# A change to a kernel

A Trainium2 kernel in Tile. Each change is traced through the code before it is run; then its result is given, and at the end why.

## The inputs

From the reference program:

~~~python
D_MODEL = 1024
BATCH = 1
SEQ = 1024
DEPTH = 1
HD = 64
QBLK = 128
A_GROUPS = 3
A_HEADS = 8
A_PATTERNS = ((128, 1), (512, 4), (2048, 16))
A_QKV_W = A_GROUPS * A_HEADS * HD
BRANCH_W = A_HEADS * HD
B_HEADS = 8
B_KV = 2
NSA_CMP_BLK = 32
NSA_CMP_STRIDE = 16
NSA_CMP_HIDDEN = 256
NSA_SEL_BLK = 64
NSA_N_SEL = 16
NSA_WINDOW = 512
C_HEADS = 8
C_KV = 2
C_WINDOW = 128
N_BRANCH = 3
DEEPNORM_ALPHA = (2 * DEPTH) ** 0.25
DEEPNORM_BETA = (8 * DEPTH) ** -0.25
LN_EPS = 1e-5
NEG = -1e30
FORCE_SCORE = 1e4
ATTN_SCALE = HD ** -0.5
IN_WIDTHS = (A_QKV_W, A_QKV_W, A_QKV_W, BRANCH_W,
             B_HEADS * HD, B_KV * HD, B_KV * HD, B_KV * HD, B_KV * HD, B_KV * HD, B_KV * HD,
             BRANCH_W, B_HEADS * 3,
             C_HEADS * HD, C_KV * HD, C_KV * HD, BRANCH_W,
             N_BRANCH * D_MODEL)
IN_COLS = sum(IN_WIDTHS)
kernel_name = "hybrid_dilated_nsa_swa_gated_deepnorm"
_drawn_inputs = setup_inputs
def setup_inputs(seed: int = 0) -> dict:
    key = jax.random.key(seed)
    ks = jax.random.split(key, 11)
    x = jax.random.normal(ks[0], (BATCH, SEQ, D_MODEL), jnp.float32)
    w_in = jax.random.normal(ks[1], (DEPTH, D_MODEL, IN_COLS), jnp.float32) * D_MODEL ** -0.5
    b_in = 0.02 * jax.random.normal(ks[2], (DEPTH, IN_COLS), jnp.float32)
    w_cmp1 = jax.random.normal(ks[3], (DEPTH, 2, NSA_CMP_BLK * HD, NSA_CMP_HIDDEN), jnp.float32) * (NSA_CMP_BLK * HD) ** -0.5
    w_cmp2 = jax.random.normal(ks[4], (DEPTH, 2, NSA_CMP_HIDDEN, HD), jnp.float32) * NSA_CMP_HIDDEN ** -0.5
    cmp_pos = 0.02 * jax.random.normal(ks[5], (DEPTH, 2, NSA_CMP_BLK, HD), jnp.float32)
    sinks = 0.5 * jax.random.normal(ks[6], (DEPTH, C_HEADS), jnp.float32)
    w_branch = jax.random.normal(ks[7], (DEPTH, N_BRANCH, BRANCH_W, D_MODEL), jnp.float32) * (BRANCH_W ** -0.5 * DEEPNORM_BETA)
    w_out = jax.random.normal(ks[8], (DEPTH, D_MODEL, D_MODEL), jnp.float32) * (D_MODEL ** -0.5 * DEEPNORM_BETA)
    ln_g = 1.0 + 0.02 * jax.random.normal(ks[9], (DEPTH, D_MODEL), jnp.float32)
    ln_b = 0.02 * jax.random.normal(ks[10], (DEPTH, D_MODEL), jnp.float32)
    return {"x": x, "w_in": w_in, "b_in": b_in, "w_cmp1": w_cmp1, "w_cmp2": w_cmp2,
            "cmp_pos": cmp_pos, "sinks": sinks, "w_branch": w_branch, "w_out": w_out,
            "ln_g": ln_g, "ln_b": ln_b}
def setup_inputs(seed=0):
    import zlib
    import numpy as np
    out = dict(_drawn_inputs(seed))
    spreads = {}
    factors = {'b_in': 8.0, 'cmp_pos': 64.0, 'sinks': 23.617, 'ln_g': 8.107, 'ln_b': 8.315}
    for name, (base, spread) in spreads.items():
        noise = np.random.default_rng([zlib.crc32(name.encode()), seed]).standard_normal(out[name].shape)
        drawn = base * np.exp(spread * noise) if base else spread * noise
        out[name] = __import__('jax').numpy.asarray(drawn.astype(out[name].dtype))
    for name, factor in factors.items():
        out[name] = (out[name] * factor).astype(out[name].dtype)
    return out
~~~

## The kernel

This version passes the check below. Parts that the changes do not touch are left out, as marked.

~~~python
from contextlib import ExitStack
import numpy as np
import concourse.bass as bass
import concourse.tile as tile
from concourse import mybir
from concourse._compat import with_exitstack
F32 = mybir.dt.float32
F32R = mybir.dt.float32r
AF = mybir.ActivationFunctionType
OP = mybir.AluOpType
PSUM = bass.MemoryType.PSUM
P = 128
S = 1024
D = 1024
KT = 8
NB = 8
BIG = 1.0e30
INIT = 3.0e38
ALPHA = 2.0 ** 0.25
EPS = 1e-5
SEL_W, CMP_W = 1024, 120
TILES = {}
_n = 0
for _p in range(4):
    for _g in range(3):
        for _x in "qkv":
            TILES["a" + _x, _p, _g] = _n
            _n += 1
    TILES["ag", _p] = _n
    _n += 1
for _x in ("bck", "bcv", "bsk", "bsv", "bwk", "bwv", "ck", "cv"):
    TILES[_x] = _n
    _n += 1
for _p in range(4):
    for _x in ("bq", "bg", "cq", "cg"):
        TILES[_x, _p] = _n
        _n += 1
for _b in range(3):
    for _d in range(8):
        TILES["mg", _b, _d] = _n
        _n += 1
NT = _n
def _columns():
    w = [1536, 1536, 1536, 512, 512, 128, 128, 128, 128, 128, 128, 512, 24, 512, 128, 128, 512, 3072]
    names = ["aq", "ak", "av", "ag", "bq", "bck", "bcv", "bsk", "bsv", "bwk", "bwv", "bg", "bgate",
             "cq", "ck", "cv", "cg", "mg"]
    at = dict(zip(names, np.concatenate([[0], np.cumsum(w)[:-1]])))
    cols = np.zeros((NT, P), np.int64)
    i = np.arange(P)
    for key, n in TILES.items():
        if isinstance(key, str):
            cols[n] = at[key] + i
        elif key[0] in ("aq", "ak", "av"):
            cols[n] = at[key[0]] + 512 * key[2] + 128 * key[1] + i
        elif key[0] == "ag":
            cols[n] = at["ag"] + 128 * key[1] + i
        elif key[0] == "mg":
            cols[n] = at["mg"] + 1024 * key[1] + 128 * key[2] + i
        else:
            cols[n] = at[key[0]] + np.where(i < 64, 64 * key[1] + i, 64 * (key[1] + 4) + i - 64)
    return cols, at["bgate"] + np.arange(24)
def _constants():
    f = np.float32
    p = np.arange(P)[:, None]
    u = np.arange(SEL_W)[None, :]
    d = p + 896 - u
    sel = np.where(d >= 0, d, BIG).astype(f)
    v = np.arange(P)[None, :]
    far = np.where(v > p, p + 512 - v, BIG).astype(f)
    u = np.arange(CMP_W)[None, :]
    d = p - 16 * (u - 56) - 31
    cmp_ = np.where(d >= 0, d, BIG).astype(f)
    i, r = p % 32, p // 32
    v = np.arange(256)[None, :]
    d = i + 224 - v
    g1 = np.where((d >= 0) & (d <= 128), 4 * d, BIG).astype(f)
    g2 = np.where((d >= 0) & (d <= 512) & (d % 4 == 0), 4 * d, BIG).astype(f)
    d = 4 * i + r + 128 - v
    g0 = np.where((d >= 0) & (d <= 128), d, BIG).astype(f)
    d = p + 128 - v
    c = np.where((d >= 0) & (d <= 127), d, BIG).astype(f)
    ident = np.eye(P, dtype=f)
    rows = (p >= 31).astype(f)
    return np.concatenate([ident, rows, sel, far, cmp_, g1, g2, g0, c], axis=1)
C_ID, C_ROW, C_SEL = 0, 128, 129
C_A = C_SEL + SEL_W + P + CMP_W
C_C = C_A + 768
B_STRIP = SEL_W + P + CMP_W
NG, NH, NE, NPS = 22, 33, 4, 4
LAG_MID, LAG_BACK = 3.5, 2.0
NWOP = 9
C1, C2 = 2, 4
AHEAD, AHEAD_LAST, Y_FIRST = 2, 2, "b"
A_BR = dict(by_tile=1, wide=True)
C_BR = dict(by_tile=1)
NPR = 3
C_FIRST, B_FIRST = (2, 0), (5, 3)
A_FILL = {(0, 0): 3, (0, 1): 1, (0, 2): 2, (0, 3): 3, (0, 4): 3, (0, 5): 1, (0, 6): 1, (0, 7): 2, (3, 5): 1, (3, 7): 1}
A_FILL.update({(1 + i // 8, i % 8): 1 for i in range(14)})
NFIRST = 3
T_FILL = ((0, 1), (1, 1), (1, 1), (1, 2))
ORDER = {"c": ((0, 1, 2, 3), (4, 5, 6, 7)), "b": ((0, 1, 2, 3), (6, 7, 4, 5))}
@with_exitstack
def trunk(ctx: ExitStack, tc: tile.TileContext, xt, x, w, wg, bt, bv, bg, w1, w2, pos, sinks, wbr, wout,
          lng, lnb, const, out):
    nc = tc.nc
    a_slope = [float(2.0 ** (-8.0 * (i + 1) / 24)) for i in range(24)]
    b_slope = [float(2.0 ** -(i + 1)) for i in range(8)]
    cpool = ctx.enter_context(tc.tile_pool(name="cpool", bufs=1))
    dpsum = tc.tile_pool(name="psum", bufs=8, space=PSUM)
    psum = dpsum.__enter__()
    dram = ctx.enter_context(tc.tile_pool(name="dram", bufs=1, space=bass.MemoryType.DRAM))
    ident = cpool.tile([P, P], F32, name="ident")
    btile = cpool.tile([P, NT], F32, name="btile")
    sink = cpool.tile([P, 8], F32, name="sink")
    nsink = cpool.tile([P, 8], F32, name="nsink")
    gts = cpool.tile([P, 8, 24], F32, name="gts")
    rowm = cpool.tile([P, 1], F32, name="rowm")
    ydram, ystored = {}, {}
    hdram = {}
    def load(dst, src):
        nc.sync.dma_start(out=dst, in_=src)
    def store(dst, src):
        nc.sync.dma_start(out=dst, in_=src)
    free = {"act": 0.0, "dve": 0.0, "pool": 0.0, "now": 0.0}
    def busy(e, us):
        free[e] = max(free[e], free["now"]) + us
    def pick(**us):
        e = min(us, key=lambda k: max(free[k], free["now"]) + us[k])
        busy(e, us[e])
        return e
    def width(ap):
        return int(np.prod(ap.shape[1:])) / 1000.0
    def evac_copy(o, i):
        n = width(i)
        if pick(act=0.05 + 0.84 * n, dve=0.07 + 1.04 * n) == "act":
            nc.scalar.copy(o, i)
        else:
            nc.vector.tensor_copy(o, i)
    def high(o, i):
        n = width(i)
        if pick(act=0.1 + 0.84 * n, dve=0.07 + 0.53 * n) == "act":
            nc.scalar.copy(o, i)
        else:
            nc.vector.tensor_copy(o, i)
    def combine(op, o, a, b):
        n = width(a)
        e = nc.gpsimd if pick(dve=0.07 + 1.04 * n, pool=0.1 + 2.2 * n) == "pool" else nc.vector
        e.tensor_tensor(o, a, b, op=op)
    def split(o_hi, o_lo, i):
        high(o_hi, i)
        combine(OP.subtract, o_lo, i, o_hi.bitcast(F32))
    def mm3(ps, hi, lo, mh, ml, first, last):
        n = len(mh)
        for k in range(n):
            h, l = hi[:, k * P:(k + 1) * P], lo[:, k * P:(k + 1) * P]
            nc.tensor.matmul(ps, h, mh[k], start=(first and k == 0), stop=False, skip_group_check=True)
            nc.tensor.matmul(ps, h, ml[k], start=False, stop=False, skip_group_check=True)
            nc.tensor.matmul(ps, l, mh[k], start=False, stop=(last and k == n - 1), skip_group_check=True)
    XOPS = ("b11", "b22", "t3", "b21", "t2", "t1")
    kept = tc.tile_pool(name="kept", bufs=1, side="right")
    kpool = kept.__enter__()
    dpool = tc.tile_pool(name="dpool", bufs=2)
    dp = dpool.__enter__()
    xh, xl = {}, {}
    xh["t4"] = [kpool.tile([P, 512], F32R, name=f"xh_t4{j}", bufs=1) for j in range(4)]
    xl["t4"] = [kpool.tile([P, 512], F32R, name=f"xl_t4{j}", bufs=1) for j in range(4)]
    for o in XOPS:
        xh[o] = [dp.tile([P, 512], F32R, name=f"xh_{o}{j}", bufs=1) for j in range(4)]
        xl[o] = [dp.tile([P, 512], F32R, name=f"xl_{o}{j}", bufs=1) for j in range(4)]
    pairs = [(("mg", 0, 0), ("mg", 0, 1)), (("mg", 0, 2), ("mg", 0, 3)), (("cq", 0), ("cq", 1)), (("cq", 2), ("cq", 3)), ("ck", "cv")]
    for p in (0, 2):
        for g in range(3):
            pairs += [((t, p, g), (t, p + 1, g)) for t in ("aq", "ak")]
    pairs += [("values", g) for g in range(3)]
    pairs += [("bck", "bcv"), ("bsk", "bwk"), ("bsv", "bwv"), (("bq", 0), ("bq", 1)), (("bq", 2), ("bq", 3))]
    for br in "abc":
        pairs += [((br + "g", p), (br + "g", p + 1)) for p in (0, 2)]
    for b in range(3):
        pairs += [(("mg", b, d), ("mg", b, d + 1)) for d in range(0, 8, 2) if b or d > 2]
    order = pairs[::-1]
    def weights(n1, n2):
        return dp.tile([P, 2, 1024], F32, tag="raw", name=f"w{n1}", bufs=2), n1, n2
    def wsplit(v, o, n, hi, lo, e):
        both = dp.tile([P, 2, 512], F32R, tag="wop", name=f"{o}_{n}", bufs=NWOP)
        hi[o], lo[o] = both[:, 0], both[:, 1]
        nc.scalar.copy(hi[o], v)
        e.tensor_sub(lo[o], v, hi[o].bitcast(F32))
    def w_sums(v, raw, e):
        v["a11"], v["a12"], v["a22"] = raw[:, 0, :512], raw[:, 0, 512:], raw[:, 1, 512:]
        e.tensor_add(v["s1"], raw[:, 1, :512], v["a22"])
        e.tensor_sub(v["s2"], v["s1"], v["a11"])
        e.tensor_sub(v["s4"], v["a12"], v["s2"])
        e.tensor_sub(v["s3"], v["a11"], raw[:, 1, :512])
    def xsplit(o, j, v):
        nc.scalar.copy(xh[o][j], v)
        nc.vector.tensor_sub(xl[o][j], v, xh[o][j].bitcast(F32))
    def two(tag, name, bufs):
        t_ = dp.tile([P, 2, 512], F32, tag=tag, name=name, bufs=bufs)
        return t_[:, 0], t_[:, 1]
    wgt = dp.tile([P, 4 * KT, 32], F32, tag="tm", name="wgt", bufs=3)[:, :KT]
    load(wgt, wg)
    gp = psum.tile([P, NB, 24], F32, tag="ps", name="gp")
    early = []
    def start_pair(k1, k2):
        raw, n1, n2 = weights(TILES[k1], TILES[k2])
        load(raw[:, 0], w[n1])
        u = {"raw": raw, "hi": {}, "lo": {}, "done": 0}
        u["ps"] = [psum.tile([P, 512], F32, tag="ps", name=f"de{n1}_{i}") for i in range(2)]
        for i, o in enumerate(("a11", "a12")):
            wsplit(raw[:, 0, i * 512:(i + 1) * 512], o, n1, u["hi"], u["lo"], nc.vector)
        early.append(u)
    ts = []
    def tsplits():
        j, v = ts.pop(0)
        for o in ("t2", "t1", "t3", "t4"):
            xsplit(o, j, v[o])
    for j in range(4):
        r = []
        for i in range(2):
            if 2 * j + i < 5:
                t_ = dp.tile([P, S], F32, tag="out", name=f"xr{i}{j}", bufs=5)
                load(t_, xt[j + 4 * i])
                r.append((t_[:, :512], t_[:, 512:]))
            else:
                t_ = dp.tile([P, 2, 512], F32, tag="wop", name=f"xr{i}{j}", bufs=NWOP)
# ... lines 227 to 243 left out
        nc.vector.tensor_sub(v["t4"], v["b21"], v["t2"])
        for u in early:
            for jj in range(u["done"], j + 1):
                for i, (a, b) in enumerate((("a11", "b11"), ("a12", "b21"))):
# ... lines 248 to 252 left out
        if j == 2:
            for u, (k1, k2) in zip(early, order):
                load(u["raw"][:, 1], w[TILES[k2]])
        if j == 3:
            load(btile, bt)
            for i, (u, (k1, k2)) in enumerate(zip(early, order)):
                t_ = two("out" if i else "tm", f"s12{TILES[k1]}", 5 if i else 3) + two("out", f"s43{TILES[k1]}", 5)
                u["v"] = dict(zip(("s1", "s2", "s4", "s3"), t_))
                w_sums(u["v"], u["raw"], nc.vector)
                wsplit(u["v"]["s4"], "s4", TILES[k1], u["hi"], u["lo"], nc.vector)
                u["ps"].append(psum.tile([P, 512], F32, tag="ps", name=f"de{TILES[k1]}_2"))
                mm3(u["ps"][2], u["hi"]["s4"], u["lo"]["s4"], xh["b22"], xl["b22"], True, True)
        if j:
            tsplits()
    def small_setup():
        load(ident, const[:, C_ID:C_ID + P])
        load(rowm, const[:, C_ROW:C_ROW + 1])
        load(sink, sinks.to_broadcast([P, 8]))
        nc.vector.tensor_scalar(nsink, sink, -1.0, None, op0=OP.mult)
    def gates_b():
        bgb = dp.tile([P, 24], F32, tag="sel2", name="bgb", bufs=1)
        load(bgb, bg.to_broadcast([P, 24]))
        nc.vector.tensor_tensor(gts, gp, bgb[:, None, :].to_broadcast([P, 8, 24]), op=OP.add)
        nc.scalar.activation(gts, gts, AF.Tanh, scale=0.5)
        nc.vector.tensor_scalar(gts, gts, 0.5, 0.5, op0=OP.mult, op1=OP.add)
        nc.vector.tensor_scalar(gts[:, 0, 0:24:3], gts[:, 0, 0:24:3], rowm, None, op0=OP.mult)
    def stack(key, o):
        hi = [dp.tile([P, S], F32R, tag="out", name="hi", bufs=5) for s in range(2)]
        half_ = [(slice(0, 64), slice(64, 128)), (slice(64, 128), slice(0, 64))]
        if key[0] == "aq":
            def view(t):
                return t.rearrange("p (b i r) -> p b r i", b=8, r=4)
# ... lines 285 to 295 left out
        lo = [o.bitcast(F32R), dp.tile([P, S], F32R, tag="out", name="lo", bufs=5)]
# ... lines 297 to 304 left out
    def early_sums(u, k1, c1):
        n1 = TILES[k1]
        u["c1"] = c1
        nc.scalar.copy(u["c1"], u["ps"][0])
        u["o1"] = dp.tile([P, S], F32, tag="out", name=f"o{n1}", bufs=5)
        nc.vector.scalar_tensor_tensor(u["o1"][:, :512], u["ps"][1], btile[:, n1:n1 + 1], u["c1"],
                                       op0=OP.add, op1=OP.add)
    def dense_pair(k1, k2, queue, u):
        n1, n2 = TILES[k1], TILES[k2]
        if u:
            raw, hi, lo = u["raw"], u["hi"], u["lo"]
        else:
            raw, hi, lo = weights(n1, n2)[0], {}, {}
            load(raw[:, 0], w[n1])
            load(raw[:, 1], w[n2])
        if k1[0] == "aq":
            nc.vector.tensor_scalar(raw, raw, -0.125, None, op0=OP.mult)
            b1, b2 = btq[:, n1:n1 + 1], btq[:, n2:n2 + 1]
        else:
            b1, b2 = btile[:, n1:n1 + 1], btile[:, n2:n2 + 1]
        v = u["v"] if u else dict(zip(("s1", "s2", "s3", "s4"), two("st", f"s12_{n1}", 2) + two("st", f"s34_{n1}", 2)))
        def split(o):
            wsplit(v[o], o, n1, hi, lo, nc.vector if u is early[0] else nc.gpsimd)
        if not u:
            v["a11"] = raw[:, 0, :512]
            split("a11")
            w_sums(v, raw, nc.vector)
        put_off = not u and (k1[0] == "mg" or k1[0] in ("bg", "cg"))
        for o in ("s2", "s1", "s3", "a22") if u else ("s2", "s1", "a12", "s3", "s4", "a22"):
            if o != "a22" or not put_off:
                split(o)
            elif (k1, k2) in order[-2:]:
                ready[k2] = [kstrip(f"l{x}{n2}", 512, F32R) for x in "hl"]
                nc.scalar.copy(ready[k2][0], v["a22"])
                nc.gpsimd.tensor_sub(ready[k2][1], v["a22"], ready[k2][0].bitcast(F32))
        ps = [u and i == 0 or psum.tile([P, 512], F32, tag="ps", name=f"dn{n1}_{i}") for i in range(5)]
        tm = dict(zip(("c1", "c5", "c2", "c3"), two("tm", f"c15{n1}", 3) + two("tm", f"c23{n1}", 3)))
        def prod(i, a, b, first, last):
            mm3(ps[i], hi[a], lo[a], xh[b], xl[b], first, last)
        o1 = u["o1"] if u else dp.tile([P, S], F32, tag="out", name=f"o{n1}", bufs=5)
        o2 = dp.tile([P, S], F32, tag="out", name=f"o{n2}", bufs=5)
        def half(o, h, key, src):
            r = fold(key)
            if r > 1:
                return (o.rearrange("p (r c) -> p c r", r=r)[:, h * 512 // r:(h + 1) * 512 // r],
                        src.rearrange("p (c r) -> p c r", r=r))
            return o[:, h * 512:(h + 1) * 512], src
# ... lines 352 to 362 left out
        if u:
            d, e = half(o1, 1, k1, ps[0])
            nc.vector.scalar_tensor_tensor(d, e, b1, half(o1, 1, k1, tm["c2"])[1], op0=OP.add, op1=OP.add)
        prod(2, "s1", "t1", True, True)
        nc.scalar.activation(tm["c5"], ps[2], AF.Identity, bias=b2, scale=1.0)
        if u:
            d = half(o1, 1, k1, ps[2])[0]
            nc.vector.tensor_add(d, d, half(o1, 1, k1, ps[2])[1])
        else:
            prod(0, "a12", "b21", False, True)
            d, e = half(o1, 0, k1, ps[0])
            nc.scalar.activation(d, e, AF.Identity, bias=b1, scale=1.0)
        prod(3, "s3", "t3", True, True)
        nc.vector.tensor_add(tm["c3"], ps[3], tm["c2"])
        d, e = half(o2, 1, k2, tm["c3"])
        nc.gpsimd.tensor_add(d, e, half(o2, 1, k2, tm["c5"])[1])
        if not u:
            prod(2, "s4", "b22", False, True)
            d, e = half(o1, 1, k1, ps[2])
            nc.vector.scalar_tensor_tensor(d, e, b1, half(o1, 1, k1, tm["c2"])[1], op0=OP.add, op1=OP.add)
        if put_off:
            later[k2] = dram.tile([P, 512], F32, name=f"l{n2}")
            queue.dma_start(out=later[k2], in_=tm["c3"])
        else:
            prod(4, "a22", "t4", True, True)
            d, e = half(o2, 0, k2, ps[4])
            nc.vector.scalar_tensor_tensor(d, e, b2, half(o2, 0, k2, tm["c3"])[1], op0=OP.add, op1=OP.add)
        for k, o in ((k1, o1), (k2, o2)):
            if k[0] in ("bq", "cq") or k in ("bsk", "bwk", "ck") or k[0] in ("aq", "ak") and k[2] == 0:
                parts = stack(k, o)
                hdram[k] = [dram.tile([P, S], F32, name=f"h{TILES[k]}_{i}") for i in range(len(parts))]
# ... lines 394 to 403 left out
            elif k[0] in ("ag", "bg", "cg"):
                t_ = dp.tile([P, S], F32, tag="out", name="gt", bufs=5)[:, at]
# ... lines 406 to 408 left out
            hdram[k] = dram.tile([P, S], F32, name=f"h{TILES[k]}")
            queue.dma_start(out=hdram[k][:, at], in_=o)
    def dense_values(g):
# ... lines 412 to 415 left out
        bias = dp.tile([P, 2, 512], F32, tag="out", name=f"vb{g}", bufs=5)
        load(bias[:, 0], bv[g:g + 1].to_broadcast([P, 512]))
        nc.gpsimd.tensor_sub(bias[:, 1, :256], bias[:, 0, :256], bias[:, 0, 256:])
        b1, b2, b12 = [t_[:, None, :].to_broadcast([P, 2, 256]) for t_ in (
            bias[:, 0, :256], bias[:, 0, 256:], bias[:, 1, :256])]
        def big(tag, o, bufs, dt=F32):
            return dp.tile([P, 2, 512], dt, tag=tag, name=f"v{o}{g}", bufs=bufs)
# ... lines 423 to 425 left out
        def split(o):
            hi[o], lo[o] = big("wop", f"h{o}", NWOP, F32R), big("wop", f"l{o}", NWOP, F32R)
            nc.scalar.copy(hi[o], v[o])
            nc.gpsimd.tensor_sub(lo[o], v[o], hi[o].bitcast(F32))
        def prod(ps, a, b, first, last):
            for t_ in range(4):
                at = slice(t_ * P, t_ * P + P)
                to = ps[t_ // 2][:, t_ % 2 * 256:t_ % 2 * 256 + 256].rearrange("p (q d) -> p q d", q=2)
                for k in range(4):
                    c = slice(k * P, k * P + P)
                    for i, (x_, w_) in enumerate(((xh, hi), (xh, lo), (xl, hi))):
                        nc.tensor.matmul(to, x_[b][k][:, at], w_[a][:, :, c],
                                         start=(first and t_ % 2 == k == i == 0), stop=(last and k == 3 and i == 2),
                                         skip_group_check=True)
        def banks(i):
            return [psum.tile([P, 512], F32, tag="ps", name=f"vn{g}_{i}{j}") for j in range(2)]
        def flat(t_):
            return [t_[:, j].rearrange("p (t q) -> p t q", t=2) for j in range(2)]
        def block(t_):
            t_ = t_.rearrange("p q (t d) -> p t q d", t=4)
            return [t_[:, 2 * j:2 * j + 2] for j in range(2)]
        def four(t_):
            return [x_.rearrange("p t (q d) -> p t q d", q=2) for x_ in t_]
        def bank(ps):
            return [x_.rearrange("p (t q) -> p t q", t=2) for x_ in ps]
        def leave(m, c, t_):
            for q in range(2):
                k = "av", 2 * m + q, g
                if k not in hdram:
                    hdram[k] = dram.tile([S, P], F32, name=f"h{TILES[k]}")
                store(hdram[k][c * 512:(c + 1) * 512].rearrange("(t p) d -> p t d", p=P),
                      t_[:, q].rearrange("p (t d) -> p t d", d=P))
# ... lines 458 to 469 left out
        split("s4")
        split("a22")
        c12, c3 = big("tm", "c12", 3), big("tm", "c3", 3)
        p0 = banks(0)
        prod(p0, "a11", "b11", True, True)
        for o, i in zip(flat(c12), bank(p0)):
            nc.vector.tensor_add(o, i, b2)
        p1 = banks(1)
        prod(p1, "s2", "t2", True, True)
        for o, i in zip(flat(c12), bank(p1)):
            nc.vector.tensor_add(o, i, o)
        o11 = big("out", "o11", 5)
        for o, i in zip(block(o11), flat(c12)):
            nc.gpsimd.tensor_add(o, i.rearrange("p t (q d) -> p t q d", q=2),
                                 b12.rearrange("p t (q d) -> p t q d", q=2))
        p2 = banks(2)
        prod(p2, "s1", "t1", True, True)
        o21 = big("out", "o21", 5)
        for o, i in zip(block(o21), four(bank(p2))):
            nc.scalar.copy(o, i)
        prod(p0, "a12", "b21", False, True)
        o10 = big("out", "o10", 5)
        for o, i in zip(block(o10), four(bank(p0))):
            nc.vector.tensor_tensor(o, i, b1.rearrange("p t (q d) -> p t q d", q=2), op=OP.add)
        leave(0, 0, o10)
        p3 = banks(3)
        prod(p3, "s3", "t3", True, True)
        for o, i, c in zip(flat(c3), bank(p3), flat(c12)):
            nc.vector.tensor_add(o, i, c)
        for o, i in zip(block(o21), four(flat(c3))):
            nc.gpsimd.tensor_add(o, o, i)
        leave(1, 1, o21)
        prod(p2, "s4", "b22", False, True)
        for o, i in zip(block(o11), four(bank(p2))):
            nc.vector.tensor_add(o, i, o)
        leave(0, 1, o11)
        p4 = banks(4)
        prod(p4, "a22", "t4", True, True)
        o20 = big("out", "o20", 5)
        for o, i, c in zip(block(o20), four(bank(p4)), four(flat(c3))):
            nc.vector.tensor_add(o, i, c)
        leave(1, 0, o20)
    def fold(key):
        if key in ("bck", "bcv"):
            return 2
        return 4 if key[0] in ("aq", "ak") and key[2] > 0 else 1
    turning = []
    later, ready = {}, {}
    def kstrip(name, n, dt=F32):
        return kpool.tile([P, n], dt, tag="ks", name=name, bufs=4)
    def to_tokens(k, vt):
        v = dp.tile([P, 8, P], F32, tag="out", name="vt", bufs=5)
        for h in range(2):
            tp = psum.tile([P, 4, P], F32, tag="ps", name="tv")
            for j in range(4):
                nc.tensor.transpose(tp[:, j], vt[:, (4 * h + j) * P:(4 * h + j + 1) * P], ident)
            evac_copy(v[:, 4 * h:4 * h + 4], tp)
        hdram[k] = dram.tile([P, S], F32, name=f"h{TILES[k]}")
        store(hdram[k], v.rearrange("p a b -> p (a b)"))
    small_setup()
    gates_b()
    kc = [cpool.tile([P, 64], F32R, name=f"kc{i}") for i in range(4)]
    vc = cpool.tile([P, 2, 64], F32, name="vc")
    nc.gpsimd.memset(vc, 0.0)
    btq = cpool.tile([P, NT], F32, name="btq")
    nc.vector.tensor_scalar(btq, btile, -0.125, None, op0=OP.mult)
    tsplits()
    c1 = two("tm", "c1", 3)
    for u, (k1, k2) in zip(early, order):
        early_sums(u, k1, c1[0])
        c1 = c1[1:]
    for i, (k1, k2) in enumerate(order):
        if k1 == "values":
            dense_values(k2)
            continue
        dense_pair(k1, k2, nc.gpsimd if i == len(pairs) - 1 else nc.sync, early[i] if i < len(early) else None)
    dpsum.__exit__(None, None, None)
    dpool.__exit__(None, None, None)
    pools = {}
    def pool(name, **kw):
        pools[name] = tc.tile_pool(name=name, reuse_waits="tile", **kw)
        return pools[name].__enter__()
    def close(name):
        pools.pop(name).__exit__(None, None, None)
    psum = pool("apsum", bufs=2, space=PSUM)
    ap = pool("ab", bufs=2)
    def slot(name, dt=F32, shape=(P, 1024)):
        return ap.tile(list(shape), dt, tag="g", name=name, bufs=NG)
    def hslot(name, dt=F32, shape=(P, 512)):
        return ap.tile(list(shape), dt, tag="h", name=name, bufs=NH)
    def etile(n, name, i):
        return ap.tile([P, n], F32, tag=f"e{i}", name=name, bufs=NE)
    def small(n, tag):
        return ap.tile([P, n], F32, tag=tag, name=tag, bufs=8)
    def ps_s(shape, name):
        return psum.tile(shape, F32, tag="s", name=name, bufs=NPS)
    def ps_t(shape, name):
        return psum.tile(shape, F32, tag="tr", name=name, bufs=NPR)
    def ps_v(name):
        return psum.tile([P, 4, P], F32, tag="pv", name=name, bufs=8 - NPS - NPR)
    waiting = {"mid": [], "back": []}
    def drain(stage, left):
        q = waiting[stage]
        while q and sum(u[0] for u in q[1:]) >= left:
            u = q.pop(0)
            u[1 if stage == "mid" else 2]()
            if stage == "mid":
                waiting["back"].append(u)
                drain("back", LAG_BACK)
    def unit(us, front, mid, back):
        free["now"] += us
        front()
        waiting["mid"].append([us, mid, back])
        drain("mid", LAG_MID)
    def flush(n=0):
        while waiting["mid"] or waiting["back"]:
            q = waiting["mid" if waiting["mid"] else "back"]
            u = q.pop(0)
            if q is waiting["mid"]:
                u[1]()
                waiting["back"].append(u)
            else:
                u[2]()
            filled(n)
    def softmin(e, ps, strip, init, m, scale=1.0):
        busy("dve", 0.08 + 1.04 * width(e))
        nc.vector.tensor_tensor_reduce(e, ps, strip, scale, init, OP.add, OP.min, m)
    def expo(e, m, den):
        busy("act", 0.28 + 0.84 * width(e))
        nc.scalar.activation(e, e, AF.Exp, bias=m, scale=-1.0, accum_out=den)
    def scale_by(e, c):
        n = width(e)
        if pick(dve=0.13 + 0.53 * n, act=0.19 + 0.84 * n) == "dve":
            nc.vector.tensor_scalar(e, e, c, None, op0=OP.mult)
        else:
            nc.scalar.activation(e, e, AF.Copy, scale=c)
    def gated(key, pv, gate, cols, view=lambda t: t):
        n = cols.stop - cols.start
        h, c = divmod(cols.start, 512)
        y = hslot("y", shape=(P, n))
        busy("dve", 0.07 + 1.04 * n / 1000)
        nc.vector.tensor_mul(view(y), pv, view(gate))
        if (key, h) not in ydram:
            ydram[key, h] = dram.tile([P, 512], F32, name="y_%s%d_%d" % (*key, h))
        nc.gpsimd.dma_start(out=ydram[key, h][:, c:c + n], in_=y)
        ystored[key, h] = ystored.get((key, h), 0) + n
    def fetch_values(p, g):
        t, h = slot(f"av{p}{g}", shape=(P, 8, P)), hdram["av", p, g]
        if g:
            load(t.rearrange("p (c r) d -> p c (r d)", c=2), h.rearrange("(c p r) d -> p c (r d)", c=2, r=4))
        else:
            load(t, h.rearrange("(j p) d -> p j d", p=P))
        return t
    def fetch(key, t):
        load(t if len(t.shape) == 2 else t.rearrange("p a b -> p (a b)"), hdram[key])
        return t
    def branch_steps(br, out_tile, halves=(0, 1), ahead=AHEAD, wide=False, by_tile=0):
        bi = "abc".index(br)
        yh, yl, ws, wt = {}, {}, {}, {}
        def prepare_y(h, d):
            for p in range(4) if d == 0 else ():
                yr = hslot(f"yr{br}{p}")
                assert ystored[(br, p), h] == 512
                load(yr, ydram[(br, p), h])
                if wide:
                    both = slot(f"y{br}{p}", F32R, shape=(P, 2, 512))
                    yh[h, p], yl[h, p] = both[:, 0], both[:, 1]
                else:
                    yh[h, p], yl[h, p] = hslot(f"yh{br}{p}", F32R), hslot(f"yl{br}{p}", F32R)
                split(yh[h, p], yl[h, p], yr)
        def prepare(*hds):
            for part in (prepare_y, prepare_w) if br in Y_FIRST else (prepare_w, prepare_y):
                for h, d in hds:
                    part(h, d)
        def prepare_w(h, d):
# ... lines 645 to 651 left out
            load(th, hdram["mg", bi, d][:, h * 512:(h + 1) * 512])
            before = None
            if br != "a":
                before = hslot(f"ma{br}{d}")
                load(before, mdram[h, d])
            wt[h, d] = hi, lo, th, before
        def step(h, d):
            hi, lo, th, before = wt.pop((h, d))
            ps = psum.tile([P, 512], F32, tag="s", name="dbr", bufs=NPS)
            mm3(ps, hi, lo, [yh[h, p] for p in range(4)], [yl[h, p] for p in range(4)], True, True)
            m = hslot(f"m{br}{d}")
            busy("dve", 0.6)
            nc.vector.scalar_tensor_tensor(m, th, 1.0, ps, op0=OP.add, op1=OP.mult)
            if before is not None:
                combine(OP.add, m, m, before)
            out_tile(h, d, m)
# ... lines 668 to 673 left out
    def spill(h, d, m):
        mdram[h, d] = dram.tile([P, 512], F32, name=f"m_{h}{d}")
        store(mdram[h, d], m)
    fill = []
    def filled(n=1):
        for _ in range(n):
            if fill:
                us, step = fill.pop(0)
                step()
                free["now"] += us
                for q in waiting.values():
                    if q:
                        q[-1][0] += us
    def late_steps():
        keys_ = sorted(later, key=lambda k: (k not in ready, k[0] != "mg" or k[1] > 0, k[0] == "mg", k[1:]))
        parts = {}
        def prepare(k):
            n = TILES[k]
            c = hslot(f"lc{n}")
            load(c, later[k])
            if k in ready:
                parts[k] = *ready[k], c
                return
            raw, hi, lo = hslot(f"lr{n}"), hslot(f"lh{n}", F32R), hslot(f"ll{n}", F32R)
            load(raw, w[n][:, 512:])
            nc.scalar.copy(hi, raw)
            busy("act", 0.6)
            nc.gpsimd.tensor_sub(lo, raw, hi.bitcast(F32))
            parts[k] = hi, lo, c
        def step(k):
            hi, lo, c = parts.pop(k)
            ps = ps_s([P, 512], "dl")
            mm3(ps, hi, lo, xh["t4"], xl["t4"], True, True)
            n = TILES[k]
            busy("dve", 0.6)
            busy("act", 0.6)
            nc.vector.scalar_tensor_tensor(c, ps, btile[:, n:n + 1], c, op0=OP.add, op1=OP.add)
            t_ = c
            if k[0] == "mg":
                nc.scalar.activation(c, c, AF.Tanh, scale=0.5)
            else:
                t_ = hslot(f"lt{n}")
                nc.scalar.activation(t_, c, AF.Tanh, scale=0.5)
                busy("dve", 0.6)
                nc.vector.scalar_tensor_tensor(t_, t_, 1.0, c, op0=OP.add, op1=OP.mult)
            store(hdram[k][:, :512], t_)
        def both(i):
            if i + 1 < len(keys_) and i + 1 > len(ready):
                prepare(keys_[i + 1])
            step(keys_[i])
        def begin():
            for k in keys_[:len(ready)]:
                prepare(k)
        steps = [(2.7, lambda i=i: both(i)) for i in range(len(keys_))]
        n = len(ready)
        return [(0, begin)] + steps[:n] + [(0, lambda: prepare(keys_[n]))] + steps[n:]
    def compress_steps(which):
        w1s, d = {}, {}
        def tmp(name):
            return hslot(f"{name}{which}")
        def loads():
            h = hdram["bck" if which == 0 else "bcv"]
            d["k2"] = slot(f"k2{which}", shape=(P, 2, 512))
            for o in range(2):
                load(d["k2"][64 * o:64 * o + 64], h[:, 512 * o:512 * o + 512].rearrange("(s p) c -> p s c", s=2))
            d["pt"] = ap.tile([P, 16], F32, tag="pos", name=f"pos{which}", bufs=2)
            load(d["pt"], pos[which])
            for c in range(4):
                chunk(c)
        def chunk(c):
            w1s[c] = hslot(f"w1_{which}{c}", shape=(P, 2, 256))
            load(w1s[c], w1[which, c])
        def first(c):
# ... lines 747 to 751 left out
            for j in range(2):
                o = 2 * c + j
                i, to = d["k2"][:, :, o:o + 8 * 62 + 1:8], st[:, j].rearrange("p (s n) -> p s n", s=2)
                if pick(act=0.35, dve=0.25) == "act":
                    nc.scalar.activation(to, i, AF.Identity, bias=d["pt"][:, o:o + 1], scale=1.0)
                else:
                    nc.vector.tensor_scalar(to, i, d["pt"][:, o:o + 1], None, op0=OP.add)
            for j in range(2):
                nc.tensor.matmul(d["ph"][:126], st[:, j, :126], w1s[c][:, j], start=(c == 0 and j == 0),
                                 stop=(c == 7 and j == 1))
        def gelu():
            x1, x2, th = [tmp(n)[:126, :256] for n in ("cx", "cx2", "cth")]
            nc.scalar.copy(x1, d["ph"][:126])
            nc.vector.tensor_mul(x2, x1, x1)
            nc.vector.tensor_scalar(x2, x2, 0.044715, 1.0, op0=OP.mult, op1=OP.add)
            nc.vector.tensor_mul(x2, x2, x1)
            nc.scalar.activation(th, x2, AF.Tanh, scale=float(np.sqrt(2.0 / np.pi)))
            nc.vector.scalar_tensor_tensor(x1, th, 1.0, x1, op0=OP.add, op1=OP.mult)
            d["x1"] = x1
            d["wt"] = tmp("cw2")[:, :128].rearrange("p (a b) -> p a b", a=2)
            load(d["wt"], w2[which])
        def turn():
            tp = ps_t([P, 2, 126], "xtp")
            for c in range(2):
                nc.tensor.transpose(tp[:, c], d["x1"][:, c * P:(c + 1) * P], ident[:126, :126])
            d["hT"] = tmp("chT")[:, :252].rearrange("p (a b) -> p a b", a=2)
            nc.vector.tensor_copy(d["hT"], tp)
        def second_k():
# ... lines 780 to 786 left out
            nc.vector.memset(t, 0.0)
            nc.vector.tensor_scalar(t[:, :63], po[:, :63], 0.5, None, op0=OP.mult)
            for s in range(2):
                a, b = slice(64 * s, 64 * s + 64), slice(64 - 64 * s, 128 - 64 * s)
# ... lines 791 to 793 left out
        def second_v():
            hT, wt = d["hT"], d["wt"]
            po = ps_t([P, 2, 64], "pvc")
            for s in range(2):
                for c in range(2):
                    nc.tensor.matmul(po[64:127, s], hT[:, c, 63 * s:63 * s + 63], wt[:, c],
                                     start=(c == 0 and s == 0), stop=(c == 1), skip_group_check=True)
            nc.vector.tensor_scalar(vc[64:127], po[64:127], 0.5, None, op0=OP.mult)
        return [(0, loads)] + [(1.0, lambda c=c: first(c)) for c in range(8)] + [
            (0, gelu), (0.3, turn), (0.3, second_v if which else second_k)]
    def a_load(p, also=lambda: None):
        t = {g: [fetch((x, p, g), slot(f"{x}{p}{g}")) for x in ("aq", "ak")] for g in (1, 2)}
        t[0] = [a_near(p, 0)]
        also()
        for g in range(3):
            t[g].append(fetch_values(p, g))
        return t
    def a_near(p, h):
        ts = [hslot(f"a0_{p}{h}{i}") for i in range(6)]
        for t, src in zip(ts, hdram["aq", p, 0] + hdram["ak", p, 0]):
            load(t, src[:, h * 512:(h + 1) * 512])
        return [t.bitcast(F32R) for t in ts]
    def a_attention(p, t):
        strips = []
        for s in range(2):
            st = kstrip(f"ast{p}{s}", 768) if p else slot(f"ast{p}{s}", shape=(P, 768))
            h = 2 * p + s
            for i, g in enumerate((1, 2, 0)):
                nc.vector.tensor_scalar(st[:, 256 * i:256 * i + 256],
                                        con_a[:, 256 * i:256 * i + 256],
                                        a_slope[8 * g + h], None, op0=OP.mult)
            strips.append(st)
        u_, st = fetch(("ag", p), slot(f"ag{p}")), {}
        for b in range(NB):
            if b == 2:
                t[0].insert(1, a_near(p, 1))
            unit(1.6 + 0.1 * b, *a_unit(p, b, t, strips, u_, st))
            filled(A_FILL.get((p, b), 0))
    def a_unit(p, b, t, strips, gate, st):
        v0, (q1, k1, v1), (q2, k2, v2) = t[0][-1], t[1], t[2]
        v1, v2 = [v.rearrange("p (c r) d -> p r c d", r=4) for v in (v1, v2)]
        gb, bl = divmod(b, 4)
# ... lines 836 to 842 left out
        def front():
            mn, den, rc = small(2, "mn"), small(2, "den"), small(2, "rc")
            u["e"], ps = [etile(tot, "ae", s) for s in range(2)], [ps_s([P, 2, 256], "as1") for s in range(2)]
            for s in range(2):
                hs = slice(64 * s, 64 * s + 64)
                if wid < npad:
                    nc.gpsimd.memset(u["e"][s][:, :2 * npad].rearrange("p (g c) -> p g c", g=2)[:, :, wid:], BIG)
                for i, (q, k) in enumerate(((q1, k1), (q2, k2))):
                    for r in range(4):
                        nc.tensor.matmul(ps[s][32 * r:32 * r + 32, i, :wid],
# ... lines 853 to 920 left out
    def stacked(key, s, h):
        t = hslot(f"{key[0]}{key[1]}{s}{h}")
        load(t, hdram[key][s][:, h * 512:(h + 1) * 512])
        return t.bitcast(F32R)
    def keys(key, first=None):
        n = 64 if first else 0
        ts = [xp.tile([P, 1024 + n], F32, name=f"{key}{i}", bufs=1) if first else slot(f"{key}{i}") for i in range(4)]
        for i, t in enumerate(ts):
            load(t[:, n:n + 1024], hdram[key][i])
            if first:
                nc.vector.tensor_copy(t[:, :n].bitcast(F32R), first[i])
        return [t.bitcast(F32R) for t in ts]
    def values(key):
        return fetch(key, slot(key, shape=(P, 8, P)) if key == "cv" else xp.tile([P, 8, P], F32, name=key, bufs=1))
    def scores(pss, qs, ks, b, c0, n):
        bl = slice(b % 4 * P, b % 4 * P + P)
        for s in range(2):
            for i in range(2):
                nc.tensor.matmul(pss[s], qs[s][:, bl], ks[2 * i + s][:, c0:c0 + n], start=(i == 0), stop=(i == 1))
    def halves(br, us, unit_of, first):
        for h in range(2):
            if (br, h) == ("b", 1):
                fill.extend(first_b)
            for pp in range(2):
# ... lines 945 to 953 left out
                for j, b in enumerate(ORDER[br][h]):
                    for p in ps:
# ... lines 956 to 958 left out
                        if i >= first[h]:
                            filled(-(-len(fill) // (n - i)))
                        unit(us(b), *unit_of(p, b, qs[p], gates, state))
    def turned(state, b, s, c, w):
        g = c // w
        if (b, s, g) not in state:
            state[b, s, g] = (slot if w == 4 else hslot)("pt", shape=(P, w, 2, P))
        return state[b, s, g]
    def products(state, b, p, vs, w, br, gates):
# ... lines 968 to 972 left out
        for j, v in enumerate(vs):
            for s in range(2):
                nc.tensor.matmul(pv[64 * s:64 * s + 64, :, b % 2], v[s], state[b, s, j // w][:, j % w],
                                 start=(j == 0), stop=(j == len(vs) - 1), skip_group_check=True)
        if b % 2 == 1:
            c = b % 4 // 2 * 256
# ... lines 979 to 982 left out
    def b_unit(p, b, qs, gates, state):
# ... lines 984 to 1029 left out
        def mid():
            nfar = (near + far) // P
            for s in range(2):
                e1, e2 = u["e1"][s], u["e2"][s]
                units = [(e1, j * P) for j in range(b + 1)] + [(e2, j * P) for j in range(nfar)] + [(e2, tot - P)]
                for u0 in range(0, len(units), 4):
                    us = units[u0:u0 + 4]
                    tp = ps_t([P, 4, P], "btp")
                    for j, (e, k) in enumerate(us):
                        nc.tensor.transpose(tp[:, j], e[:, k:k + P], ident)
                    evac_copy(turned(state, b, s, u0, 4)[:, :len(us), p % 2], tp[:, :len(us)])
        def back():
            vs = [vse[:, j] for j in range(b + 1)]
            vs += [vwi[:, b + 1 - near // P + j] for j in range(near // P)]
            vs += [vwi[:, b - 4]] if far else []
            vs = [[v[:, :64], v[:, 64:]] for v in vs] + [[vc[:, 0], vc[:, 1]]]
            products(state, b, p, vs, 4, "b", gates)
        return front, mid, back
    def c_unit(p, b, qs, gates, state):
# ... lines 1049 to 1051 left out
        def front():
# ... lines 1053 to 1056 left out
            for s in range(2):
                h = p + 4 * s
                nc.gpsimd.tensor_copy(u["e"][s][:, n:n + 1], nsink[:, h:h + 1])
                softmin(u["e"][s][:, :n], ps[s][:, :n], con_c[:, 256 - n:256], nsink[:, h:h + 1], mn[:, s:s + 1],
                        b_slope[h])
# ... lines 1062 to 1065 left out
        def mid():
            tp = ps_t([P, 2, 2, P], "ctp")
            for s in range(2):
                for j in range(nk):
                    nc.tensor.transpose(tp[:, s, j], u["e"][s][:, j * P:(j + 1) * P], ident)
            for s in range(2):
                evac_copy(turned(state, b, s, 0, 2)[:, :nk, p % 2], tp[:, s, :nk])
        def back():
            vs = [vcc[:, b + 1 - nk + j] for j in range(nk)]
            products(state, b, p, [[v[:, :64], v[:, 64:]] for v in vs], 2, "c", gates)
        return front, mid, back
    wo, ms = {}, {}
    def split_fixed(hi, lo, t):
        nc.scalar.copy(hi, t)
        nc.vector.tensor_sub(lo, t, hi.bitcast(F32))
    def out_weights(i):
        for k in range(KT):
            w, both = hslot(f"wo{k}{i}"), slot(f"wos{k}{i}", F32R, shape=(P, 2, 512))
            load(w, wout[k][:, i * 512:(i + 1) * 512])
            wo[k, i] = both[:, 0], both[:, 1]
            split_fixed(*wo[k, i], w)
            if i == 0:
                m = hslot(f"m{k}")
                load(m, mdram[0, k])
                ms[0, k] = hslot(f"mh0{k}", F32R), hslot(f"ml0{k}", F32R)
                split_fixed(*ms[0, k], m)
    def merged(h, d, m):
        ms[h, d] = hslot(f"mh{h}{d}", F32R), hslot(f"ml{h}{d}", F32R)
        split(*ms[h, d], m)
    late = []
    def block_out(b, n=(0, 0)):
        h, cm = b // 4, slice(b % 4 * P, b % 4 * P + P)
        c = slice(b * P, (b + 1) * P)
        cols = [slice(i * 512, (i + 1) * 512) for i in range(2)]
        xr, sq = etile(1024, f"xres{b}", 0), etile(1024, f"sq{b}", 0)
        load(xr, x[c, :])
        nc.scalar.mul(xr, xr, ALPHA)
        sm = small(12, "ln")
        sum0, sum1, shift, half_, q0, q1, mean, d, e, v, r, f = [sm[:, i:i + 1] for i in range(12)]
        for i, ch in enumerate(cols):
            ps = ps_s([P, 512], "do")
            for k in range(KT):
                (mh, ml), (hi, lo) = ms[h, k], wo[k, i]
                nc.tensor.matmul(ps, mh[:, cm], hi, start=(k == 0), stop=False)
                nc.tensor.matmul(ps, mh[:, cm], lo, start=False, stop=False)
                nc.tensor.matmul(ps, ml[:, cm], hi, start=False, stop=(k == KT - 1))
            nc.vector.scalar_tensor_tensor(xr[:, ch], ps, 0.25, xr[:, ch], op0=OP.mult, op1=OP.add,
                                           accum_out=(sum0, sum1)[i])
            if i == 0:
                nc.vector.tensor_scalar(shift, sum0, -2.0 / D, None, op0=OP.mult)
                nc.vector.tensor_scalar(half_, sum0, -1.0 / D, None, op0=OP.mult)
            nc.scalar.activation(sq[:, ch], xr[:, ch], AF.Square, bias=shift, scale=1.0, accum_out=(q0, q1)[i])
            if i == 0:
                nc.vector.tensor_scalar(e, q0, 0.25 / D, 0.25 * EPS, op0=OP.mult, op1=OP.add)
            filled(n[i])
        nc.vector.scalar_tensor_tensor(mean, sum1, -1.0 / D, half_, op0=OP.mult, op1=OP.add)
        nc.vector.tensor_sub(d, mean, shift)
        nc.vector.scalar_tensor_tensor(d, d, -0.25, d, op0=OP.mult, op1=OP.mult)
        nc.vector.tensor_add(e, e, d)
        nc.vector.scalar_tensor_tensor(v, q1, 0.25 / D, e, op0=OP.mult, op1=OP.add)
        nc.scalar.activation(r, v, AF.Sqrt)
        for ch in cols:
            nc.vector.scalar_tensor_tensor(sq[:, ch], xr[:, ch], mean, gb[:, ch], op0=OP.add, op1=OP.mult)
        nc.vector.reciprocal(f, r)
        nc.vector.scalar_tensor_tensor(f, v, f, r, op0=OP.mult, op1=OP.add)
        nc.vector.reciprocal(f, f)
        for ch in cols if b == NB - 1 else [slice(0, D)]:
            nc.vector.scalar_tensor_tensor(sq[:, ch], sq[:, ch], f, bb[:, ch], op0=OP.mult, op1=OP.add)
            late.append((out[c, ch], sq[:, ch]))
    def leave(n=0):
        while len(late) > n:
            store(*late.pop(0))
    con_a = slot("con_a", shape=(P, 768))
    load(con_a, const[:, C_A:C_A + 768])
    t = a_load(0)
    late_ = late_steps()
    fill += late_[:NFIRST] + compress_steps(0) + late_[NFIRST:] + compress_steps(1)
    a_attention(0, t)
    con_c = ap.tile([P, 256], F32, name="con_c", bufs=1)
    load(con_c, const[:, C_C:C_C + 256])
    con_f = ap.tile([P, P + CMP_W], F32, name="con_f", bufs=1)
    load(con_f, const[:, C_SEL + SEL_W:C_SEL + B_STRIP])
    for p in range(1, 4):
        if p == 3:
            *fill[:], turn, second = fill
            first_a = branch_steps("a", spill, **A_BR)
            fill += first_a[:C1] + [turn] + first_a[C1:C2] + [second] + first_a[C2:]
        a_attention(p, a_load(p))
    kept.__exit__(None, None, None)
    xp = pool("extra", bufs=1, side="right")
    kc_, vcc = keys("ck"), values("cv")
    halves("c", lambda b: 0.9, c_unit, C_FIRST)
    con_b = slot("con_b")
    load(con_b, const[:, C_SEL:C_SEL + SEL_W])
    kse, kwi = keys("bsk", kc), keys("bwk")
    vse, vwi = values("bsv"), values("bwv")
    fill += branch_steps("c", spill, **C_BR)
    first_b, last_b = branch_steps("b", spill, (0,)), branch_steps("b", merged, (1,), AHEAD_LAST, True)
    halves("b", lambda b: 0.7 + 0.35 * 2 * (min(b + 1, 5) + b + 1), b_unit, B_FIRST)
    filled(99)
    out_weights(0)
    flush()
    out_weights(1)
    gb, bb = slot("lng"), slot("lnb")
    load(gb, lng.to_broadcast([P, D]))
    load(bb, lnb.to_broadcast([P, D]))
    fill += last_b
    for b in range(4):
        block_out(b, T_FILL[b])
    filled(99)
    leave(1)
    for b in range(4, 8):
        block_out(b)
        leave(0 if b == 7 else 1)
    close("extra")
    close("ab")
    close("apsum")
def build(arrays):
    import concourse.bacc as bacc
    nc = bacc.Bacc("TRN2", target_bir_lowering=False, num_devices=1, dynamic_dma_scratch_size=4096)
    args = [nc.dram_tensor(f"in_{n}", a.shape, mybir.dt.from_np(a.dtype), kind="ExternalInput").ap()
            for n, a in arrays.items()]
    out = nc.dram_tensor("out_0", (S, D), F32, kind="ExternalOutput").ap()
    with tile.TileContext(nc, schedule_with_timeline_sim=True) as tc:
        trunk(tc, *args, out)
    return nc
def layout(inputs):
    g = {k: np.asarray(v) for k, v in inputs.items()}
    x = np.ascontiguousarray(g["x"][0])
    cols, gate = _columns()
    w_in, b_in = g["w_in"][0], g["b_in"][0]
    perm = np.concatenate([np.where(np.arange(P) < 64, 64 * p + np.arange(P), 64 * (p + 3) + np.arange(P))
                           for p in range(4)])
    wbr = np.stack([g["w_branch"][0, 0], g["w_branch"][0, 1][perm], g["w_branch"][0, 2][perm]])
    a = {
        "xt": np.ascontiguousarray(x.T).reshape(KT, P, S),
        "x": x,
        "w": np.ascontiguousarray(w_in[:, cols].reshape(KT, P, NT, P).transpose(2, 1, 0, 3)).reshape(NT, P, KT * P),
        "wg": np.pad(w_in[:, gate].reshape(KT, P, 24).transpose(1, 0, 2), ((0, 0), (0, 0), (0, 8))),
        "bt": np.ascontiguousarray(b_in[cols].T),
        "bv": np.stack([np.concatenate([b_in[cols[TILES["av", p, q]]] for p in range(4)]) for q in range(3)]),
        "bg": b_in[gate].reshape(1, 24),
        "w1": np.ascontiguousarray(g["w_cmp1"][0].reshape(2, 8, 2, P, 256).transpose(0, 1, 3, 2, 4)),
        "w2": np.ascontiguousarray(g["w_cmp2"][0].reshape(2, 2, P, 64).transpose(0, 2, 1, 3)),
        "pos": np.ascontiguousarray(g["cmp_pos"][0].reshape(2, 16, P).transpose(0, 2, 1)),
        "sinks": g["sinks"].reshape(1, 8),
        "wbr": np.ascontiguousarray(wbr.reshape(3, 4, P, 8, P).transpose(0, 3, 2, 1, 4)).reshape(3, 8, P, 512),
        "wout": np.ascontiguousarray(g["w_out"][0].reshape(KT, P, D)),
        "lng": g["ln_g"].reshape(1, D),
        "lnb": g["ln_b"].reshape(1, D),
        "const": _constants(),
    }
    return {k: np.ascontiguousarray(v) for k, v in a.items()}
def kernel(**inputs):
    from concourse.bass_utils import run_bass_kernel_spmd
    arrays = layout(inputs)
    nc = build(arrays)
    r = run_bass_kernel_spmd(nc, [{f"in_{n}": a for n, a in arrays.items()}], core_ids=[0])
    return np.asarray(r.results[0]["out_0"]).reshape(1, S, D)
~~~

## The check

Each version is built for the chip and then run in the instruction-level simulator with its race detector on. The run must end, and the outputs must be finite and agree with the reference within bounds. A version can fail by a data race, a semaphore race, a deadlock, NaN or inf, wrong values, a read of memory that it has not written, or a refusal by the build. The simulator fills memory that was never written with NaN and refuses most reads of bytes that still belong to an earlier tile. Tile gives a tile its slot at its first write; tiles of one tag take their slots in the order in which the code first writes them, while other ready work may be reordered; a deadlock over slots is found when the kernel is built.

## Change 1, to the kernel above

~~~diff
--- before.py
+++ after.py
@@ -86,7 +86,7 @@
 C_A = C_SEL + SEL_W + P + CMP_W
 C_C = C_A + 768
 B_STRIP = SEL_W + P + CMP_W
-NG, NH, NE, NPS = 22, 33, 4, 4
+NG, NH, NE, NPS = 20, 35, 4, 4
 LAG_MID, LAG_BACK = 3.5, 2.0
 NWOP = 9
 C1, C2 = 2, 4
~~~

### Trace

1. There is one hunk. `NG` goes from 22 to 20: the `bufs` of tag "g" in pool "ab", the tag behind `slot()`. `NH` goes from 33 to 35: the `bufs` of tag "h", behind `hslot()`. `NE` and `NPS` keep the value 4. No PSUM bank, semaphore, shape or index is edited.

2. Space. A g slot holds 1024 fp32 values, 4096 B per partition, and an h slot holds 512, 2048 B. The g tag loses 8192 B and the h tag gains 4096 B, so "ab" shrinks by 4096 B. The build gains room, and a lack of space is excluded.

3. Tag h. Two more slots with the same order of first writes only loosen its waits. Tile orders the reuse of each slot for itself, so no race follows. What remains is whether 20 g slots suffice wherever several must be live together.

4. Attention b, h = 1, order (6, 7, 4, 5). `units` for b = 7 has 8 + 5 + 1 = 14 entries (the near/far counts sit partly in left-out lines, but `back` agrees with them). In groups of four that is 4 tiles per s, 8 tiles in all; b = 6 has 13 entries, also 8 tiles. `unit` runs mid(p0,7) before back(p1,6), so 16 "pt" tiles are live in code order. With the four "bwk" tiles and `con_b` the sum is 21, above 20. Is that a cycle?

5. It is not by itself. The products of (p1,6) read only `state[6,...]`, `vse`, `vwi` and `vc`, all written before, and need no later g tile. The scheduler may place that ready work ahead of the blocked evacuation, which frees 8 slots. The hard set for one b is 8 + 4 + 1 = 13. This place costs delay at most, on the printed lines.

6. Attention a. `a_load` takes 4 query/key tiles and 3 value tiles, plus `ag`, `con_a`, two strips for p = 0 and one `k2`. Two consecutive p give about 17 to 20, but those of the earlier p are released by its own remaining units. Part of `a_unit` is left out, so its own g tiles cannot be counted; nothing is concluded there.

7. The tail. `out_weights(0)` does `both = slot(f"wos{k}{i}", F32R, shape=(P, 2, 512))` for k = 0..7: 8 g tiles. `out_weights(1)` adds 8, total 16. `gb, bb = slot("lng"), slot("lnb")` adds 2, total 18. How long do they live? `block_out` reads `wo[k, i]` for all k and both i on every b, and `gb[:, ch]`, `bb[:, ch]` as well. The last reader of all 18 is `block_out(7)`.

8. After that comes `fill += last_b`, where `last_b = branch_steps("b", merged, (1,), AHEAD_LAST, True)`. Against the signature `(br, out_tile, halves, ahead, wide, by_tile)` the fifth argument sets `wide=True`. So `prepare_y` with h = 1, d = 0 does, for p = 0..3, `both = slot(f"y{br}{p}", F32R, shape=(P, 2, 512))`: 4 g tiles, written first by `split`. They run from `filled` inside `block_out(0)` onward, after the 18 in code order.

9. Walk the slots with 20. The 16 "wos" tiles take 16, "lng" and "lnb" take 17 and 18, y for p = 0 takes 19, and y for p = 1 takes 20. The y tile of p = 2 needs a 21st and p = 3 a 22nd. The old `NG` was exactly 22, which fits the sum.

10. Can any of the 20 be freed first? The y tiles of p = 0 and 1 are released after the last `step(1, d)`. Every step calls `mm3` with `[yh[h, p] for p in range(4)]`, so it needs p = 2 and 3. The other 18 wait for `block_out(7)`, which reads `ms[1, k]`, made by `merged(1, d, m)` from those same steps. The cycle is closed: y of p = 2 waits for a slot, the slot waits for `block_out(7)`, and that waits for `step(1, d)`, which waits for y of p = 2.

11. Does reordering avoid it, as in step 5? Tiles of one tag are first written in code order, so y cannot overtake the weights. Ready work such as `block_out(0)` to `block_out(2)` reads `ms[0, k]` and can finish, yet frees no weight tile. The two added h slots serve another tag. `prepare_w` is partly left out; any g tile it takes only adds demand.

12. Weighing. Space closes by step 2, and the over-demand of step 4 resolves through ready work. The tail needs 22 mutually held g tiles against 20 on every schedule. The forecast is a slot deadlock found while the kernel is being built, before any value is computed.

Verdict before the run: it deadlocks (chance of passing: 3 in 100).

### Result

The version deadlocked.

~~~text
DeadlockException: Deadlock detected!
Tile yb2_15277 (needed by I-15278, InstTensorCopy from kernel.py::145) is waiting for a slot of tag 'g' of pool 'ab' (bufs=20); all of that tag's slots are held by lnb_15200, lng_15199, wos00_15006, wos01_15160, wos10_15017, wos11_15165, wos20_15028, wos21_15170, wos30_15039, wos31_15175, wos40_15050, wos41_15180, wos50_15061, wos51_15185, wos60_15072, wos61_15190, wos70_15083, wos71_15195, yb0_15267, yb1_15272.
If the tiles on a line above must be live at the same time, raise bufs= for their tag or give some of them another tag.
  line 1222, in kernel: nc = build(arrays)
  line 1189, in build: with tile.TileContext(nc, schedule_with_timeline_sim=True) as tc:
~~~

## Trying a fix

Steps 7 to 10 found it: the 20 holders of tag "g" are sixteen "wos", "lng", "lnb", `yb0` and `yb1`; `yb2` waits. Two lasting tiles must leave the tag. `vse` and `vwi` are dead after `flush()`, so their equal-sized slots in "extra" can carry `gb` and `bb`.

~~~diff
--- before.py
+++ after.py
@@ -932,5 +932,5 @@
         return [t.bitcast(F32R) for t in ts]
     def values(key):
-        return fetch(key, slot(key, shape=(P, 8, P)) if key == "cv" else xp.tile([P, 8, P], F32, name=key, bufs=1))
+        return fetch(key, slot(key, shape=(P, 8, P)) if key == "cv" else xp.tile([P, 8, P], F32, tag=key, name=key, bufs=1))
     def scores(pss, qs, ks, b, c0, n):
         bl = slice(b % 4 * P, b % 4 * P + P)
@@ -1167,5 +1167,6 @@
     flush()
     out_weights(1)
-    gb, bb = slot("lng"), slot("lnb")
+    gb = xp.tile([P, D], F32, tag="bsv", name="lng", bufs=1)
+    bb = xp.tile([P, D], F32, tag="bwv", name="lnb", bufs=1)
     load(gb, lng.to_broadcast([P, D]))
     load(bb, lnb.to_broadcast([P, D]))
~~~

The tail then holds 16 weight tiles and 4 y tiles, exactly the 20 slots kept by the change. "extra" does not grow, since both shapes take 4096 B per partition. The loads of `gb` and `bb` wait for the last products of attention b, which need nothing from the tail. With zero slack, a g tile in a left-out line could still block, but the old count of 22 fitted equally tightly, so this is unlikely. Chance of passing: 91 in 100.

The patched version passed the check.

The run confirms the cure: with `lng` and `lnb` in "extra", the build completes and the outputs agree, though the patched version was not run on a chip. It keeps the 20 and 35 slots of the change. `gb` and `bb` now wait for the last readers of `vse` and `vwi`. Tag "g" has no slack left in the tail. The explicit `tag=key` was not tested alone.

## Why change 1 failed

The rule comes from the message and from Tile's slot allocation: tiles that must be live at the same time need a slot each, and a tag is served in the code's order of first writes. Before the change, `NG` = 22 equalled the tail's demand of 16 + 2 + 4, so the last two y tiles had slots. The two extra "h" slots could not help another tag.

On a chip. The build stops while the instructions are being ordered, so no program exists and nothing reaches a chip.

The trace in hindsight. The forecast of a deadlock was right, and by the real cause; steps 7 to 10 decided it. Step 4 assumed near/far counts that partly sit in left-out lines of `b_unit`; step 6 left the g tiles of `a_unit` uncounted, because `a_unit` is cut. The message names only the tail and reports no stall at the place of step 4, and the patched version passed with the same 20 slots, so neither place deadlocks at that count. Step 11 left open whether `prepare_w` takes g tiles; the holder list contains none of its tiles, and the pass shows that any it might take did not block.

To carry over. When a change lowers the `bufs` of a shared tag, count for each phase the tiles of that tag that are held together, including those taken by queued steps such as `last_b`. Where they outnumber the slots, find the last reader of each holder: the build deadlocks if every one of these readers depends, directly or through other work, on a tile still waiting for a slot.
